# A change to a kernel

A Trainium2 kernel in Tile for eight cores. Each change is traced through the code before it is run; then its result is given, and at the end why.

## The inputs

From the reference program:

~~~python
D_MODEL = 1024
BATCH = 1
SEQ = 512
DEPTH = 1
GRID_W = 64
CTX_LEN = 256
HEAD_DIM = 64
N_HEADS = 16
N_KV_HEADS = 4
GROUP = N_HEADS // N_KV_HEADS
ATTN_W = N_HEADS * HEAD_DIM
KV_W = N_KV_HEADS * HEAD_DIM
WINDOW = 128
ATTN_BLOCK = 128
ATTN_SCALE = HEAD_DIM ** -0.5
ROPE_BASE = 10000.0
ROPE_PAIRS = HEAD_DIM // 4
POOL_WINDOWS = (2, 4, 8, 16)
N_POOL_GROUPS = len(POOL_WINDOWS)
POOL_W = D_MODEL
POOL_GROUP_W = POOL_W // N_POOL_GROUPS
IN_W = ATTN_W + 2 * KV_W + POOL_W + 2 * D_MODEL
SPLIT_POINTS = (ATTN_W, ATTN_W + KV_W, ATTN_W + 2 * KV_W,
                ATTN_W + 2 * KV_W + POOL_W, ATTN_W + 2 * KV_W + POOL_W + D_MODEL)
N_EXPERTS = 32
TOP_K = 4
D_FF = D_MODEL
SWIGLU_ALPHA = 1.702
SWIGLU_LIMIT = 7.0
EXPERT_BLOCK = 128
NORM_EPS = 1e-5
NEG_INF = -1e30
kernel_name = 'hybrid_dit_gqa_pool_moe_block'
_drawn_inputs = setup_float32
def setup_float32(seed: int = 0) -> dict:
    key = jax.random.key(0)
    ks = jax.random.split(key, 24)
    def nrm(k, shape, scale):
        return jax.random.normal(k, shape, jnp.float32) * scale
    D = D_MODEL
    return {
        'x': nrm(ks[0], (BATCH, SEQ, D), 1.0),
        'c': nrm(ks[1], (BATCH, D), 1.0),
        'ctx': nrm(ks[2], (BATCH, CTX_LEN, D), 1.0),
        'c_ctx': nrm(ks[3], (D,), 1.0),
        'w_ada': nrm(ks[4], (DEPTH, D, 6 * D), 0.5 * D ** -0.5),
        'b_ada': nrm(ks[5], (DEPTH, 6 * D), 0.02),
        'norm1_g': 1.0 + nrm(ks[6], (DEPTH, D), 0.02),
        'norm2_g': 1.0 + nrm(ks[7], (DEPTH, D), 0.02),
        'w_in': nrm(ks[8], (DEPTH, D, IN_W), D ** -0.5),
        'b_in': nrm(ks[9], (DEPTH, IN_W), 0.02),
        'attn_sink': nrm(ks[10], (DEPTH, N_HEADS), 0.5),
        'w_pool': nrm(ks[11], (DEPTH, N_POOL_GROUPS, POOL_GROUP_W, POOL_GROUP_W), POOL_GROUP_W ** -0.5),
        'pool_scale': 1.0 + nrm(ks[12], (DEPTH, POOL_W), 0.02),
        'w_attn_br': nrm(ks[13], (DEPTH, ATTN_W, D), ATTN_W ** -0.5),
        'w_pool_br': nrm(ks[14], (DEPTH, POOL_W, D), POOL_W ** -0.5),
        'w_out': nrm(ks[15], (DEPTH, D, D), D ** -0.5),
        'w_router': nrm(ks[16], (DEPTH, D, N_EXPERTS), D ** -0.5),
        'b_router': nrm(ks[17], (DEPTH, N_EXPERTS), 0.01),
        'w_gu': nrm(ks[18], (DEPTH, N_EXPERTS, D, 2 * D_FF), D ** -0.5),
        'b_gu': nrm(ks[19], (DEPTH, N_EXPERTS, 2 * D_FF), 0.02),
        'w_down': nrm(ks[20], (DEPTH, N_EXPERTS, D_FF, D), D_FF ** -0.5),
        'b_down': nrm(ks[21], (DEPTH, N_EXPERTS, D), 0.02),
        'final_g': 1.0 + nrm(ks[22], (D,), 0.02),
    }
def setup_float32(seed=0):
    import zlib
    import numpy as np
    out = dict(_drawn_inputs(seed))
    spreads = {}
    factors = {'ctx': 3.335,
     'norm1_g': 8.0,
     'norm2_g': 19.682,
     'b_in': 6.552,
     'attn_sink': 8.0,
     'pool_scale': 7.963,
     'b_router': 48.84,
     'b_gu': 42.091,
     'b_down': 64.0,
     'final_g': 8.326}
    for name, (base, spread) in spreads.items():
        noise = np.random.default_rng([zlib.crc32(name.encode()), seed]).standard_normal(out[name].shape)
        drawn = base * np.exp(spread * noise) if base else spread * noise
        out[name] = __import__('jax').numpy.asarray(drawn.astype(out[name].dtype))
    for name, factor in factors.items():
        out[name] = (out[name] * factor).astype(out[name].dtype)
    return out
def setup_inputs():
    return {k: jnp.asarray(v).astype(jnp.bfloat16) for k, v in setup_float32(0).items()}
~~~

## The kernel

This version passes the check below. Parts that the changes do not touch are left out, as marked.

~~~python
import numpy as np
import ml_dtypes
import concourse.bass as bass
import concourse.tile as tile
from concourse import mybir
bf = mybir.dt.bfloat16
f32 = mybir.dt.float32
AF = mybir.ActivationFunctionType
ALU = mybir.AluOpType
AX = mybir.AxisListType
CORES8 = ("core_a", "core_b", "hbm")
D = 1024
SEQ = 512
C = 96
NE = 4
SCALE = 64.0 ** -0.5
EPS = 1e-5
WINDOW_NS = 2000
def input_shard_spec():
    return {
        "w_attn_br": (None, None, CORES8),
        "w_pool_br": (None, None, CORES8),
# ... lines 23 to 31 left out
def _consts():
# ... lines 33 to 55 left out
    iota = np.tile(np.arange(C, dtype=np.float32)[None, :], (n, 1))
# ... lines 57 to 59 left out
    for g, w in enumerate((2, 4, 8, 16)):
        h = w // 2
        B = np.zeros((SEQ, SEQ), np.float64)
# ... lines 63 to 66 left out
        BT = B.T
# ... lines 68 to 72 left out
def kernel(tc, ins, outs):
    nc = tc.nc
    V, S, G, T = nc.vector, nc.scalar, nc.gpsimd, nc.tensor
# ... lines 76 to 80 left out
    GROUPS = [list(range(8))]
    SYNC = mybir.DependencyInfo(mybir.DependencyClass.Sync, mybir.DependencyReason.DATA)
    with (
        tc.tile_pool(name="per", bufs=1) as per,
        tc.tile_pool(name="ring", bufs=6) as ring,
        tc.tile_pool(name="ps", bufs=4, space=bass.MemoryType.PSUM) as ps,
        tc.tile_pool(name="ps2", bufs=2, space=bass.MemoryType.PSUM) as ps2,
    ):
        def bank(shape, dt=f32):
            return ps.tile(shape, dt, tag="b", name="b")
        def rsqrt(o, v, tmp):
            yi = o.bitcast(mybir.dt.int32)
            V.tensor_scalar(yi, v.bitcast(mybir.dt.int32), 1, None, ALU.arith_shift_right)
            V.tensor_scalar(yi, yi, -1.0, 1597463007.0, ALU.mult, ALU.add)
            for _ in range(2):
                V.scalar_tensor_tensor(tmp, o, -0.5, o, ALU.mult, ALU.mult)
                V.tensor_tensor(tmp, tmp, v, ALU.mult)
                V.scalar_tensor_tensor(o, tmp, 1.5, o, ALU.add, ALU.mult)
        def bank2(shape, dt=f32):
            return ps2.tile(shape, dt, tag="b2", name="b2")
        CA = per.tile([128, 128 * 5 + C], bf, name="CA")
        ident, ones, ML, MR, US = (CA[:, i * 128:(i + 1) * 128] for i in range(5))
        IOTA = CA[:, 640:640 + C]
        am_all = per.tile([128, 16, 512], bf, name="am_all")
        attn_all, merged_all = am_all[:, 0:8, :], am_all[:, 8:16, :]
        pool_all = per.tile([128, 8, 512], bf, name="pool_all")
        out_all = am_all[0:64].rearrange("p (r h) f -> p r (h f)", h=2)
        modA = per.tile([128, 8, 2, 2], f32, name="modA")
        modB = per.tile([128, 8, 4], f32, name="modB")
        st_all = per.tile([128, 8, 132], f32, name="st_all")
        x1_all = per.tile([128, 8, 64], f32, name="x1_all")
        cols = per.tile([128, 73], f32, name="cols")
        bgu = per.tile([128, 64], f32, name="bgu")
        bdn = per.tile([4, 1024], bf, name="bdn")
        x1T = per.tile([128, 512], f32, name="x1T")
        PW = per.tile([C, NE, 512], bf, name="PW")
        xg = per.tile([128, NE, 8, C], bf, name="xg")
        modx = per.tile([128, 4, 8], f32, name="modx")
        wq = []
        def chained_load(out, in_, ns):
            d = nc.sync.dma_start(out=out, in_=in_)
            after = 0
            for prev, pns in reversed(wq):
                if after >= WINDOW_NS:
                    tc.add_manual_dep(d.ins, prev.ins.name, SYNC, reason="stream window")
                    break
                after += pns
            wq.append((d, ns))
            return d
        nch = [0]
        late_pool = [None]
        def chunk(shape):
            i = nch[0]
            nch[0] += 1
            pool = ring if i < 6 or 14 <= i < 20 else late_pool[0]
            return pool.tile(shape, bf, tag="w", name="w")
        def load_gu(e, qs):
            wg = ins["w_gu"][0, e].rearrange("(k p) f -> p k f", p=128)
            gu = []
            for q in qs:
                w = chunk([128, 2, 2048])
                for h in range(2):
                    for z in range(2):
                        chained_load(w[:, h, z * 1024:(z + 1) * 1024], wg[:, 2 * q + h, z * 1024:(z + 1) * 1024], 795)
                gu.append(w)
            return gu
        def load_dn(e):
            wd = ins["w_down"][0, e].rearrange("(k p) f -> p k f", p=128)
            dn = []
            for q in range(2):
                w = chunk([128, 4, 1024])
                for h in range(4):
                    chained_load(w[:, h, :], wd[:, 4 * q + h, :], 795)
                dn.append(w)
            return dn
        def load_expert(e):
            gu = load_gu(e, range(4))
            return gu, load_dn(e)
# ... lines 159 to 163 left out
        with cc_cm as cc:
            sm = cc.sems
            with tc.tile_pool(name="brp", bufs=1) as br:
                ar_cm = tc.tile_pool(name="early", bufs=1, side="right")
                er = ar_cm.__enter__()
                cx = er.tile([128, 2, 8], bf, name="cx")
                nc.sync.dma_start(out=cx[:, 0, :], in_=ins["c"][0].rearrange("(p k) -> p k", k=8))
                nc.scalar.dma_start(out=cx[:, 1, :], in_=ins["c_ctx"][:].rearrange("(p k) -> p k", k=8))
                wadA = er.tile([128, 8, 256], bf, name="wadA", tag="wadA")
                wada = ins["w_ada"][0].rearrange("(p k) c -> p k c", k=8)
                chained_load(wadA[:], wada[:, :, bass.ds(pid * 256, 256)], 1556)
                rowA = er.tile([56, 128], bf, name="rowA")
# ... lines 176 to 178 left out
                CF = er.tile([128, 1152], f32, name="CF")
                ROT, COS, SIN = CF[:, 0:128], CF[:, 128:640], CF[:, 640:1152]
                xin = er.tile([128, 6, 1024], bf, name="xin", tag="x12")
                rows = er.tile([17, 128], bf, name="rows")
                brow = er.tile([33, 576], bf, name="brow")
                G.memset(brow[:], 0.0)
                brr = er.tile([1, 34], bf, name="brr")
                shr = er.tile([128, 8, 33], bf, name="shr")
                G.memset(shr[:], 0.0)
                V1 = er.tile([128, 6, 65], bf, name="V1")
                V.memset(V1[:, :, 64:65], 1.0)
                KT = er.tile([65, 768], bf, name="KT")
                V.memset(KT[64:65, :], 1.0)
                stdr = er.tile([33, 768], bf, name="stdr")
                V.memset(stdr[:], 0.0)
                onef = br.tile([128, 1], bf, name="onef")
                V.memset(onef[:], 1.0)
# ... lines 196 to 198 left out
                win = er.tile([128, 8, 832], bf, name="win")
                wi = ins["w_in"][0].rearrange("(k p) c -> p k c", p=128)
                ldx = lambda t: chained_load(xin[:, t, :], ins["x"][0, t * 128:(t + 1) * 128, :] if t < 4 else ins["ctx"][0, (t - 4) * 128:(t - 3) * 128, :], 795)
                tiny = lambda o, i_: nc.sync.dma_start(out=o, in_=i_)
                for t in range(4):
                    ldx(t)
                tiny(brow[0:1, 192:256], bin_[0:1, bass.ds(kcol, 64)])
                chained_load(win[:, :, 192:256], wi[:, :, bass.ds(kcol, 64)], 728)
                tiny(brow[0:1, 0:128], bin_[0:1, bass.ds(pid * 128, 128)])
                chained_load(win[:, :, 0:128], wi[:, :, bass.ds(pid * 128, 128)], 1456)
                tiny(brow[0:1, 256:320], bin_[0:1, bass.ds(vcol, 64)])
                chained_load(CF[:, 640:1152], cf_d[:, 640:1152], 800)
                tiny(brow[32:33, 192:256], bin_[0:1, bass.ds(kcol, 64)])
                chained_load(CF[:, 0:640], cf_d[:, 0:640], 1000)
                tiny(brow[32:33, 256:320], bin_[0:1, bass.ds(vcol, 64)])
                ldx(4)
                tiny(brr[:, 0:2], ins["attn_sink"][0:1, :])
                ldx(5)
                tiny(brow[0:1, 320:448], bin_[0:1, bass.ds(pid * 128 + 3584, 128)])
                chained_load(win[:, :, 256:320], wi[:, :, bass.ds(vcol, 64)], 728)
                tiny(brow[0:1, 448:576], bin_[0:1, bass.ds(pid * 128 + 2560, 128)])
                chained_load(win[:, :, 320:576], wi[:, :, bass.ds((pid // 2) * 256 + 1536, 256)], 1589)
                tiny(brr[:, 2:34], ins["b_router"][0:1, :])
                chained_load(win[:, :, 576:704], wi[:, :, bass.ds(pid * 128 + 3584, 128)], 1456)
                tiny(rows[0:8, :], ins["norm2_g"][0].rearrange("(a b) -> a b", b=128))
                chained_load(win[:, :, 704:832], wi[:, :, bass.ds(pid * 128 + 2560, 128)], 1456)
                tiny(rows[8:16, :], ins["final_g"][:].rearrange("(a b) -> a b", b=128))
                tiny(rows[16:17, :], ins["pool_scale"][0:1, :])
                poolB = er.tile([128, 5, 128], bf, name="poolB")
                chained_load(poolB[:].rearrange("p a b -> p (a b)"), cp_d[bass.ds(pid // 2, 1), :, :].rearrange("g p f -> (g p) f"), 496)
                wpool = er.tile([128, 2, 128], bf, name="wpool")
                chained_load(wpool[:], ins["w_pool"][0, 0].rearrange("(a p) d -> p a d", p=128), 364)
                wadB = ring.tile([128, 8, 512], bf, tag="w", name="wadB")
                chained_load(wadB[:], wada[:, :, bass.ds(pid * 512 + 2048, 512)], 3144)
                wab = br.tile([128, 8, 128], bf, name="wab")
                wpb = br.tile([128, 8, 128], bf, name="wpb")
                wout = br.tile([128, 8, 128], bf, name="wout")
                wr = br.tile([128, 8, 32], bf, name="wr")
# ... lines 237 to 239 left out
                gurow = er.tile([64, 128], bf, name="gurow")
                tiny(gurow[:], ins["b_gu"][0].rearrange("e (j p) -> (e j) p", p=128))
                tiny(bdn[:], ins["b_down"][0])
                Wt = [load_expert(0)]
                ET = mybir.EngineType
                ms_cm = tc.manual_schedule(engines={ET.PE, ET.Activation, ET.DVE})
                ms_cm.__enter__()
                wz = er.tile([128, 512], bf, name="wz", tag="raw")
                V.memset(wz[:], 0.0)
                def warm(n):
                    p = bank([128, 512])
                    for _ in range(n):
                        T.matmul(p[:], wz[:, 0:128], wz[:], start=True, stop=True)
                warm(8)
                th = er.tile([128, 16], f32, name="th")
                cflat = cx[:].rearrange("p v k -> p (v k)")
                S.activation(th[:], cflat, AF.Tanh, scale=0.5)
                V.tensor_scalar(th[:], th[:], 0.5, 0.5, ALU.mult, ALU.add)
                scf = er.tile([128, 2, 8], f32, name="scf")
                V.tensor_tensor(scf[:].rearrange("p v k -> p (v k)"), th[:], cflat, ALU.mult)
                sc = er.tile([128, 2, 2, 8], bf, name="sc")
# ... lines 261 to 269 left out
                mA0 = er.tile([128, 2, 2], f32, name="mA0")
                V.tensor_copy(mA0[:], pa[:, :, 0:2])
                mA = er.tile([128, 2, 2], f32, name="mA")
                V.tensor_tensor(mA[:], mA0[:], pa[:, :, 2:4], ALU.add)
                inc = cc.remote_dma_broadcast_einops(modA[:], mA[:], remote_sem=sm[0], repeat="R p a b -> S p R a b")
                ssq = er.tile([128, 6], f32, name="ssq")
                rs1 = er.tile([128, 6], f32, name="rs1")
                rtmp = er.tile([128, 6], f32, name="rtmp")
                std = er.tile([128, 6], bf, name="std")
                rsh = er.tile([128, 2, 6], bf, name="rsh")
                xT = er.tile([128, 8, 768], bf, name="xT")
                jk = er.tile([128, 1024], bf, name="jk", tag="t1")
                rsB = er.tile([128, 768], f32, name="rsB")
                cosr = er.tile([128, 512], f32, name="cosr")
                sinr = er.tile([128, 512], f32, name="sinr")
                gs1 = er.tile([128, 2, 8], f32, name="gs1")
                wc = er.tile([128, 8, 128], bf, name="wc")
                ws = er.tile([128, 8, 320], bf, name="ws", tag="wadA")
                bro = er.tile([33, 576], bf, name="bro")
                def xtrans(t):
                    p = bank([128, 8, 128], bf)
                    for k in range(8):
                        T.transpose(p[:, k, :], xin[:, t, k * 128:(k + 1) * 128], ident)
                    return p
                def xsq(t):
                    S.activation(jk[:], xin[:, t, :], AF.Square, accum_out=ssq[:, t:t + 1])
                def stats_ops(a, b):
                    o, v, tmp = rs1[:, a:b], ssq[:, a:b], rtmp[:, a:b]
                    oi, vi = o.bitcast(mybir.dt.int32), v.bitcast(mybir.dt.int32)
                    ops = [lambda: V.tensor_scalar(v, v, 1.0 / D, EPS, ALU.mult, ALU.add),
                           lambda: V.tensor_scalar(oi, vi, 1, None, ALU.arith_shift_right),
                           lambda: V.tensor_scalar(oi, oi, -1.0, 1597463007.0, ALU.mult, ALU.add)]
                    for _ in range(2):
                        ops += [lambda: V.scalar_tensor_tensor(tmp, o, -0.5, o, ALU.mult, ALU.mult),
                                lambda: V.tensor_tensor(tmp, tmp, v, ALU.mult),
                                lambda: V.scalar_tensor_tensor(o, tmp, 1.5, o, ALU.add, ALU.mult)]
                    ops += [lambda: V.tensor_copy(rsh[:, 0, a:b], o),
                            lambda: V.tensor_tensor(std[:, a:b], v, o, ALU.mult),
                            lambda: V.tensor_tensor(rsh[:, 1, a:b], o, rsh[:, 0, a:b], ALU.subtract)]
                    return ops
                def weave(*lists):
                    lists = [list(l) for l in lists]
                    while any(lists):
                        for l in lists:
                            if l:
                                l.pop(0)()
                def stats_mm(a, b):
                    n = (b - a) * 128
                    prs = bank2([128, 512])
                    pst_ = bank2([33, 512])
                    for t in range(a, b):
                        o = slice((t - a) * 128, (t - a + 1) * 128)
                        T.matmul(pst_[:, o], std[:, t:t + 1].to_broadcast([128, 33]), ident, start=True, stop=True)
                        for j in range(2):
                            T.matmul(prs[:, o], rsh[:, j, t:t + 1].to_broadcast([128, 128]), ident, start=(j == 0), stop=(j == 1))
                    row = 0 if a == 0 else 32
                    S.copy(stdr[row:row + 1, a * 128:b * 128], pst_[row:row + 1, 0:n])
                    S.copy(rsB[:, a * 128:b * 128], prs[:, 0:n])
                    return prs
                mAr = modA[:].rearrange("p r j v -> p v (r j)")
                w5 = win[:].rearrange("p k (c j f) -> p k c j f", j=2, f=16)
                b5 = brow[0:1, :].rearrange("p (c j f) -> p c j f", j=2, f=16)
                for t in range(4):
                    p = xtrans(t)
                    xsq(t)
                    V.tensor_copy(xT[:, :, t * 128:(t + 1) * 128], p[:])
                warm(5)
                cc.wait_inc(sm[0], inc, acquire=[modA[:]])
                V.scalar_tensor_tensor(gs1[:], mAr[:, :, 8:16], 1.0, cols[:, 16:24].unsqueeze(1).to_broadcast([128, 2, 8]), ALU.add, ALU.add)
                for v in range(2):
                    V.tensor_tensor(shr[:, :, 32 * v], mAr[:, v, 0:8], cols[:, 8:16], ALU.add)
                V.tensor_tensor(gs1[:], gs1[:], cols[:, 0:8].unsqueeze(1).to_broadcast([128, 2, 8]), ALU.mult)
                for c_ in range(2):
                    V.tensor_scalar(w5[:, :, 4 + c_, 0, :], w5[:, :, 6 + c_, 1, :], -1.0, None, ALU.mult)
                    V.tensor_copy(w5[:, :, 4 + c_, 1, :], w5[:, :, 6 + c_, 0, :])
                V.tensor_scalar(b5[:, 4:6, 0, :], b5[:, 6:8, 1, :], -1.0, None, ALU.mult)
                V.tensor_copy(b5[:, 4:6, 1, :], b5[:, 6:8, 0, :])
                def scale(lo, hi):
                    return [lambda k=k: V.tensor_scalar(ws[:, k, lo:hi], win[:, k, lo:hi], gs1[:, 0, k:k + 1], None, ALU.mult) for k in range(8)]
                def proj(w, c0, n, lo, hi):
                    p = bank([n, hi - lo])
                    for k in range(8):
                        T.matmul(p[:], w[:, k, c0:c0 + n], xT[:, k, lo:hi], start=(k == 0), stop=False)
                    return p
                def proj_bias(p, b0, n, lo, hi):
                    T.matmul(p[:], bro[:, b0:b0 + n], stdr[:, lo:hi], start=False, stop=True)
                n4 = lambda ap: ap.rearrange("p (n q) -> p n q", n=4)
                Q2 = er.tile([65, 4, 2, 128], bf, name="Q2")
                weave(stats_ops(0, 4), scale(128, 256))
                pk = proj(ws, 128, 128, 0, 512)
                for op in scale(0, 128):
                    op()
                pbr = bank([33, 256])
                for k in range(8):
                    T.matmul(pbr[:], shr[:, k, :], win[:, k, 0:256], start=(k == 0), stop=(k == 7))
                xsq(4)
                prs = stats_mm(0, 4)
                pq = proj(ws, 0, 128, 0, 512)
                V.tensor_tensor(bro[:, 0:256], pbr[:], brow[:, 0:256], ALU.add)
                V.tensor_tensor(sinr[:], SIN, prs[:], ALU.mult)
                G.tensor_tensor(cosr[:], COS, rsB[:, 0:512], ALU.mult)
                proj_bias(pk, 128, 128, 0, 512)
                proj_bias(pq, 0, 128, 0, 512)
                p4 = xtrans(4)
                p5 = xtrans(5)
                raw = er.tile([128, 512], f32, tag="raw", name="raw")
                xsq(5)
                S.copy(raw[:], pq[:])
                t1 = er.tile([128, 512], f32, tag="t1", name="t1")
                t2 = er.tile([128, 512], f32, tag="t2", name="t2")
                V.tensor_tensor(t1[0:64], pk[0:64], sinr[0:64], ALU.mult)
                V.tensor_tensor(t2[0:64], pk[64:128], cosr[64:128], ALU.mult)
                V.tensor_tensor(KT[0:64, 0:512], t1[0:64], t2[0:64], ALU.add)
                rq = bank2([128, 512])
                T.matmul(rq[:], ROT, raw[:], start=True, stop=True)
                t2 = er.tile([128, 512], f32, tag="t2", name="t2")
                V.tensor_tensor(t2[:], pq[:], cosr[:], ALU.mult)
                V.tensor_copy(xT[:, :, 512:640], p4[:])
                V.tensor_copy(xT[:, :, 640:768], p5[:])
                t1 = er.tile([128, 512], f32, tag="t1", name="t1")
                qops = [lambda: V.tensor_tensor(t1[:], rq[:], sinr[:], ALU.mult)]
                for a in range(2):
                    sl = slice(a * 64, a * 64 + 64)
                    qops.append(lambda a=a, sl=sl: V.tensor_tensor(Q2[0:64, :, a, :], n4(t1[sl, :]), n4(t2[sl, :]), ALU.add))
                wcops = [lambda k=k: V.tensor_scalar(wc[:, k, :], win[:, k, 192:320], gs1[:, 1, k:k + 1], None, ALU.mult) for k in range(8)]
                weave(stats_ops(4, 6), wcops + qops)
                pkc = proj(wc, 0, 64, 512, 768)
                for op in scale(256, 320):
                    op()
                pbv = bank([33, 64])
                for k in range(8):
                    T.matmul(pbv[:], shr[:, k, :], win[:, k, 256:320], start=(k == 0), stop=(k == 7))
                V.tensor_tensor(bro[:, 256:320], pbv[:], brow[:, 256:320], ALU.add)
                stats_mm(4, 6)
                proj_bias(pkc, 192, 64, 512, 768)
                V.tensor_tensor(KT[0:64, 512:768], pkc[:], rsB[0:64, 512:768], ALU.mult)
                pb = bank([128, 34])
                T.matmul(pb[:], ones[0:1, :], brr[:], start=True, stop=True)
                nsink = er.tile([128, 2], f32, name="nsink")
                psink = er.tile([128, 2], f32, name="psink")
                brb = br.tile([128, 32], f32, name="brb")
                V.tensor_copy(brb[:], pb[:, 2:34])
                V.tensor_scalar(psink[:], pb[:, 0:2], 1.0 / SCALE, None, ALU.mult)
                V.tensor_scalar(nsink[:], pb[:, 0:2], -1.0 / SCALE, None, ALU.mult)
                un = er.tile([128, 4, 256], bf, name="un")
                def vproj():
                    pvv = bank([128, 6, 64])
                    for t in range(6):
                        w_, c0 = (ws, 256) if t < 4 else (wc, 64)
                        for k in range(8):
                            T.matmul(pvv[:, t, :], xT[:, k, t * 128:(t + 1) * 128], w_[:, k, c0:c0 + 64], start=(k == 0), stop=False)
                        T.matmul(pvv[:, t, :], stdr[:, t * 128:(t + 1) * 128], bro[:, 256:320], start=False, stop=True)
                    return pvv
                def uscale(lo, hi):
                    for k in range(lo, hi):
                        S.activation(win[:, k, 320:576], win[:, k, 320:576], AF.Copy, scale=gs1[:, 0, k:k + 1])
                def uproj(t):
                    p = bank([128, 256])
                    for k in range(8):
                        T.matmul(p[:], xT[:, k, t * 128:(t + 1) * 128], win[:, k, 320:576], start=(k == 0), stop=(k == 7))
                    S.activation(un[:, t, :], p[:], AF.Copy, scale=rs1[:, t:t + 1])
                attn = er.tile([128, 512], bf, name="attn")
                att = {}
                def band(n):
                    return max(n - 1, 0), min(n + 1, 3) + 1
                def pass1(n):
                    lo, hi = band(n)
                    nl = hi - lo
                    H = nl * 64 + 128
                    mx = er.tile([128, 2], f32, tag="mx", name="mx", bufs=2)
                    for a in range(2):
                        s = bank2([128, 2, 512])
                        q = Q2[0:64, n, a, :]
                        if nl == 2:
                            pieces = [(s[:, 0, 0:256], KT[0:64, lo * 128:hi * 128]), (s[:, 1, 0:256], KT[0:64, 512:768])]
                            masks = [(s[:, 0, 128:256], MR)] if n == 0 else [(s[:, 0, 0:128], ML)]
                        else:
                            pieces = [(s[:, 0, 0:320], KT[0:64, lo * 128:lo * 128 + 320]),
                                      (s[:, 1, 64:320], KT[0:64, 512:768]),
                                      (s[:, 1, 0:64], KT[0:64, lo * 128 + 320:hi * 128])]
                            masks = [(s[:, 0, 0:128], ML), (s[:, 0, 256:320], MR[:, 0:64]), (s[:, 1, 0:64], MR[:, 64:128])]
                        for o, kk in pieces:
                            T.matmul(o, q, kk, start=True, stop=False, skip_group_check=True)
                        for o, mm in masks:
                            T.matmul(o, ident, mm, start=False, stop=True, skip_group_check=True)
                        V.tensor_reduce(mx[:, a:a + 1], s[:, :, 0:H], AX.XY, ALU.max)
                    nm = er.tile([128, 2], bf, tag="nm", name="nm", bufs=2)
                    V.scalar_tensor_tensor(nm[:], mx[:], -1.0, nsink[:], ALU.mult, ALU.min)
                    att[n] = nm
                def pass1b(n):
                    nm = att[n]
                    pn = bank([65, 2, 128])
                    for a in range(2):
                        T.matmul(pn[:, a, :], nm[:, a:a + 1].to_broadcast([128, 65]), ident, start=True, stop=True)
                    V.tensor_copy(Q2[64:65, n, :, :], pn[64:65])
                    es = er.tile([128, 2], f32, tag="es", name="es", bufs=2)
                    V.tensor_tensor(es[:], nm[:], psink[:], ALU.add)
                    S.activation(es[:], es[:], AF.Exp, scale=SCALE)
                    att[n] = es
                def pass2(n):
                    lo, hi = band(n)
                    kts = [4, 5] + list(range(lo, hi))
                    PT = er.tile([128, 5, 2, 128], bf, tag="PT", name="PT", bufs=2)
                    q = Q2[:, n, :, :]
                    for g in range(0, len(kts), 2):
                        sub = kts[g:g + 2]
                        p = bank([128, 2, 2, 128])
                        for j, kt in enumerate(sub):
                            masked = kt < 4 and kt != n
                            T.matmul(p[:, j], KT[:, kt * 128:(kt + 1) * 128], q, start=True, stop=not masked, skip_group_check=True)
                            if masked:
                                m_ = MR if kt < n else ML
                                for a in range(2):
                                    T.matmul(p[:, j, a, :], ident, m_, start=False, stop=(a == 1), skip_group_check=True)
                        S.activation(PT[:, g:g + len(sub)], p[:, 0:len(sub)], AF.Exp, scale=SCALE)
                    att[n] = (att[n], PT, kts)
                def pv(n):
                    es, PT, kts = att[n]
                    po = bank([128, 2, 65])
                    for a in range(2):
                        for i, kt in enumerate(kts):
                            T.matmul(po[:, a, :], PT[:, i, a, :], V1[:, kt, :], start=(i == 0), stop=(i == len(kts) - 1))
                    V.tensor_tensor(es[:], es[:], po[:, :, 64], ALU.add)
                    V.reciprocal(es[:], es[:])
                    an = er.tile([128, 2, 64], bf, tag="an", name="an", bufs=2)
                    V.tensor_tensor(an[:], po[:, :, 0:64], es[:].unsqueeze(2).to_broadcast([128, 2, 64]), ALU.mult)
                    att[n] = an
                def fin(n):
                    p = bank([128, 128], bf)
                    T.transpose(p[:], att[n][:].rearrange("p a d -> p (a d)"), ident)
                    V.tensor_copy(attn[:, n * 128:(n + 1) * 128], p[:])
                def send_attn(h):
                    return cc.remote_dma_broadcast_einops(attn_all[:, :, h * 256:(h + 1) * 256], attn[:, h * 256:(h + 1) * 256], remote_sem=sm[2 if h == 0 else 9], repeat="R p f -> S p R f")
                pass1(0)
                pvv = vproj()
                uscale(0, 8)
                pass1b(0)
                pass1(1)
                V.tensor_tensor(V1[:, :, 0:64], pvv[:], rs1[:].unsqueeze(2).to_broadcast([128, 6, 64]), ALU.mult)
                pass2(0)
                pass1b(1)
                pass1(2)
                pv(0)
                pass2(1)
                uproj(0)
                pass1b(2)
                pass1(3)
                fin(0)
                pv(1)
                pass2(2)
                uproj(1)
                pass1b(3)
                fin(1)
                i2 = send_attn(0)
                pv(2)
                pass2(3)
                uproj(2)
                fin(2)
                pv(3)
                uproj(3)
                fin(3)
                i3 = send_attn(1)
                pr2 = bank([128, 17], bf)
                T.transpose(pr2[:], rows[:], ident[0:17, 0:17])
                V.tensor_copy(cols[:, 56:73], pr2[:])
                diff = er.tile([128, 2, 512], bf, name="diff")
                for ct in range(2):
                    p = bank([128, 512])
                    for t in range(4):
                        o = p[:, t * 128:(t + 1) * 128]
                        lst = [(t, 1 if t == 0 else 2 if t == 3 else 0)]
                        if t > 0:
                            lst.append((t - 1, 3))
                        if t < 3:
                            lst.append((t + 1, 4))
                        for i, (src, bi) in enumerate(lst):
                            T.matmul(o, un[:, src, ct * 128:(ct + 1) * 128], poolB[:, bi, :], start=(i == 0), stop=(i == len(lst) - 1), skip_group_check=True)
                    S.copy(diff[:, ct, :], p[:])
                pm = bank([128, 512])
                for ct in range(2):
                    T.matmul(pm[:], wpool[:, ct, :], diff[:, ct, :], start=(ct == 0), stop=(ct == 1))
                pl = er.tile([128, 512], bf, name="pl")
                V.tensor_scalar(pl[:], pm[:], cols[:, 72:73], None, ALU.mult)
                i1 = cc.remote_dma_broadcast_einops(pool_all[:], pl[:], remote_sem=sm[1], repeat="R p f -> S p R f")
                ms_cm.__exit__(None, None, None)
                pbg = bank([33, 256])
                for k in range(8):
                    T.matmul(pbg[:], shr[:, k, :], win[:, k, 576:832], start=(k == 0), stop=(k == 7))
                V.tensor_tensor(bro[:, 320:576], pbg[:], brow[:, 320:576], ALU.add)
                for k in range(8):
                    G.tensor_scalar(win[:, k, 576:832], win[:, k, 576:832], gs1[:, 0, k:k + 1], None, ALU.mult)
                sg = []
                for g, c0 in ((0, 704), (1, 576)):
                    p = proj(win, c0, 128, 0, 512)
                    proj_bias(p, c0 - 256, 128, 0, 512)
                    t_ = br.tile([128, 512], f32, name=f"sg{g}")
                    V.tensor_tensor(t_[:], p[:], rsB[:, 0:512], ALU.mult)
                    S.activation(t_[:], t_[:], AF.Tanh, scale=0.5)
                    V.tensor_scalar(t_[:], t_[:], 0.5, 0.5, ALU.mult, ALU.add)
                    sg.append(t_)
# ... lines 570 to 573 left out
                mB = br.tile([128, 4], f32, name="mB")
                mB0 = br.tile([128, 4], f32, name="mB0")
# ... lines 576 to 578 left out
                xsT = br.tile([128, 512], bf, name="xsT")
                V.tensor_copy(xsT[:], xT[:, bass.ds(pid, 1), 0:512].rearrange("p a b -> p (a b)"))
                pg = bank([128, 64], bf)
                T.transpose(pg[:], gurow[:], ident[0:64, 0:64])
                V.tensor_copy(bgu[:], pg[:])
                ar_cm.__exit__(None, None, None)
                late_cm = tc.tile_pool(name="late", bufs=8, side="right", reuse_waits="tile")
# ... lines 586 to 593 left out
                mg = br.tile([128, 512], bf, name="mg")
                im = []
                for h in range(2):
                    hs = slice(h * 256, (h + 1) * 256)
                    cc.wait_inc(sm[2 if h == 0 else 9], (i2, i3)[h], acquire=[attn_all[:, :, hs]])
                    pa_ = bank([128, 256])
                    for k in range(8):
# ... lines 601 to 606 left out
                my = br.tile([128, 8], f32, name="my")
# ... lines 608 to 610 left out
                shb = br.tile([128, 8, 128], bf, name="shb")
# ... lines 612 to 615 left out
                c0 = br.tile([128, 32], f32, name="c0")
                V.tensor_tensor(c0[:], pc0[:], brb[:], ALU.add)
                sq = br.tile([128, 512], bf, name="sq")
                yh = br.tile([128, 2, 512], bf, name="yh")
                pst = bank([128, 4, 33])
                py = bank([128, 4, 128], bf)
                yn = br.tile([128, 512], bf, name="yn")
                wrl = wr[:, bass.ds(pid, 1), :].rearrange("p a b -> p (a b)")
                wrs = br.tile([128, 32], bf, name="wrs")
                V.tensor_copy(wrs[:], wrl)
                st = br.tile([128, 132], f32, name="st")
                iyn = 0
                for h in range(2):
                    hs = slice(h * 256, (h + 1) * 256)
                    cc.wait_inc(sm[3 if h == 0 else 10], im[h], acquire=[merged_all[:, :, hs]])
                    po_ = bank([128, 256])
                    for k in range(8):
# ... lines 633 to 651 left out
                tot = br.tile([128, 4, 33], f32, name="tot")
                rs2 = br.tile([128, 4], f32, name="rs2")
                vr2 = br.tile([128, 2, 4], f32, name="vr2")
# ... lines 655 to 659 left out
                L = br.tile([128, 4, 32], f32, name="L")
                for t in range(4):
                    V.scalar_tensor_tensor(L[:, t, :], tot[:, t, 0:32], rs2[:, t:t + 1], c0[:], ALU.mult, ALU.add)
                m8 = br.tile([128, 4, 8], f32, name="m8")
                for t in range(4):
                    V.max(m8[:, t, :], L[:, t, :])
                e4 = br.tile([128, 4, 4], f32, name="e4")
                V.tensor_tensor(e4[:], m8[:, :, 0:4], m8[:, :, 0:1].to_broadcast([128, 4, 4]), ALU.subtract)
                S.activation(e4[:], e4[:], AF.Exp)
                den = br.tile([128, 4], f32, name="den")
                V.tensor_reduce(den[:], e4[:], AX.X, ALU.add)
                V.reciprocal(den[:], den[:])
                Lm = br.tile([128, 4, 4], f32, name="Lm")
                V.tensor_copy(Lm[:], L[:, :, bass.ds(pid * 4, 4)])
                mk = br.tile([128, 4, 4], f32, name="mk")
                V.tensor_tensor(mk[:], Lm[:], m8[:, :, 3:4].to_broadcast([128, 4, 4]), ALU.is_ge)
                mkb = br.tile([128, 2, 4, 4], bf, name="mkb")
# ... lines 677 to 683 left out
                pos = br.tile([128, 4, 4], f32, name="pos")
                V.tensor_copy(pos[:], ppos[:])
                ge = br.tile([128, 4, 4], f32, name="ge")
# ... lines 687 to 690 left out
                rk = br.tile([128, 4, 4], f32, name="rk")
                V.tensor_tensor(rk[:], mk[:], rs2[:].unsqueeze(2).to_broadcast([128, 4, 4]), ALU.mult)
                oh = br.tile([128, NE, 4, C], bf, name="oh")
                ow = br.tile([128, NE, 4, C], bf, name="ow")
# ... lines 695 to 713 left out
            with tc.tile_pool(name="work", bufs=2, reuse_waits="tile") as work:
                y = work.tile([C, NE, 1024], bf, name="y", tag="y", bufs=1)
                for e in range(2, NE):
                    Wt.append(load_expert(e))
                sel = work.tile([NE, NE, C], bf, tag="sel", name="sel", bufs=1)
                V.tensor_scalar(sel[:], ident[0:NE, 0:NE].unsqueeze(2).to_broadcast([NE, NE, C]), 2.0, None, ALU.mult)
                yc = work.tile([128, 8, 512], bf, tag="yc", name="yc", bufs=1)
                for e in range(NE):
                    gu, dn = Wt[e]
                    act = work.tile([128, 8, C], bf, tag="act", name="act")
                    xe = xg[:, e]
                    for hf in range(2):
# ... lines 726 to 735 left out
                        g_ = work.tile([128, 4, C], bf, tag="g_", name="g_")
                        l_ = work.tile([128, 4, C], bf, tag="l_", name="l_")
                        t_ = work.tile([128, 4, C], bf, tag="t_", name="t_")
# ... lines 739 to 771 left out
                x2 = work.tile([128, 8, 64], f32, tag="x2", name="x2", bufs=1)
                V.tensor_tensor(x2[:], pf[:].rearrange("p (k t) -> p k t", k=8), x1_all[:], ALU.add)
                sq2 = work.tile([128, 8, 64], bf, tag="sq2", name="sq2", bufs=1)
# ... lines 775 to 778 left out
                r3 = work.tile([128, 64], f32, tag="r3", name="r3", bufs=1)
                vr3 = work.tile([128, 2, 64], f32, tag="vr3", name="vr3", bufs=1)
                V.tensor_scalar(vr3[:, 0], pss[:], 1.0 / D, EPS, ALU.mult, ALU.add)
                rsqrt(r3[:], vr3[:, 0], vr3[:, 1])
                xf = work.tile([128, 8, 64], f32, tag="xf", name="xf", bufs=1)
                V.tensor_tensor(xf[:], x2[:], cols[:, 64:72].unsqueeze(2).to_broadcast([128, 8, 64]), ALU.mult)
                xo = work.tile([128, 8, 64], bf, tag="xo", name="xo", bufs=1)
# ... lines 786 to 789 left out
                zo = work.tile([64, 1024], bf, tag="zo", name="zo", bufs=1)
# ... lines 791 to 797 left out
~~~

## The check

Each version is built for the chip and then run in the instruction-level simulator with its race detector on. The run must end, and the outputs must be finite and agree with the reference within bounds. A version can fail by a data race, a semaphore race, a deadlock, NaN or inf, wrong values, a read of memory that it has not written, or a refusal by the build. The simulator fills memory that was never written with NaN and refuses most reads of bytes that still belong to an earlier tile. Tile gives a tile its slot at its first write; tiles of one tag take their slots in the order in which the code first writes them, while other ready work may be reordered; a deadlock over slots is found when the kernel is built. The race detector takes semaphore waits and drains, with what follows from them, as order. Queue order serves between TensorE's matmuls and transposes, except in the row-tile case below; on another engine it does not order a compute instruction's write after an earlier compute instruction's read, whatever the distance. It also counts as data races, when nothing orders them, two engines on one PSUM bank and 32-partition quadrant, reads included; two matmuls from different row tiles of one tiling mode into one bank and quadrant; and two Pool instructions in which different Q7 cores both read or both write the same 16 partitions, the cores being counted from each operand's start partition. A wait on an engine's compute instruction covers its earlier compute instructions. Most reads of SBUF or PSUM bytes last written under another tensor's name are refused, padding included.

## Change 1, to the kernel above

~~~diff
--- before.py
+++ after.py
@@ -244,7 +244,7 @@
                 ET = mybir.EngineType
                 ms_cm = tc.manual_schedule(engines={ET.PE, ET.Activation, ET.DVE})
                 ms_cm.__enter__()
-                wz = er.tile([128, 512], bf, name="wz", tag="raw")
+                wz = er.tile([128, 512], bf, name="wz")
                 V.memset(wz[:], 0.0)
                 def warm(n):
                     p = bank([128, 512])
@@ -356,50 +356,50 @@
                 n4 = lambda ap: ap.rearrange("p (n q) -> p n q", n=4)
                 Q2 = er.tile([65, 4, 2, 128], bf, name="Q2")
                 weave(stats_ops(0, 4), scale(128, 256))
+                pbr = bank([33, 256])
+                for k in range(8):
+                    T.matmul(pbr[:], shr[:, k, :], win[:, k, 0:256], start=(k == 0), stop=(k == 7))
                 pk = proj(ws, 128, 128, 0, 512)
                 for op in scale(0, 128):
                     op()
-                pbr = bank([33, 256])
-                for k in range(8):
-                    T.matmul(pbr[:], shr[:, k, :], win[:, k, 0:256], start=(k == 0), stop=(k == 7))
+                V.tensor_tensor(bro[:, 0:256], pbr[:], brow[:, 0:256], ALU.add)
                 xsq(4)
                 prs = stats_mm(0, 4)
+                xsq(5)
+                p4 = xtrans(4)
+                proj_bias(pk, 128, 128, 0, 512)
+                p5 = xtrans(5)
                 pq = proj(ws, 0, 128, 0, 512)
-                V.tensor_tensor(bro[:, 0:256], pbr[:], brow[:, 0:256], ALU.add)
-                V.tensor_tensor(sinr[:], SIN, prs[:], ALU.mult)
-                G.tensor_tensor(cosr[:], COS, rsB[:, 0:512], ALU.mult)
-                proj_bias(pk, 128, 128, 0, 512)
                 proj_bias(pq, 0, 128, 0, 512)
-                p4 = xtrans(4)
-                p5 = xtrans(5)
+                pbv = bank2([33, 64])
+                for k in range(8):
+                    T.matmul(pbv[:], shr[:, k, :], win[:, k, 256:320], start=(k == 0), stop=(k == 7))
+                for k in range(8):
+                    G.tensor_scalar(wc[:, k, :], win[:, k, 192:320], gs1[:, 1, k:k + 1], None, ALU.mult)
+                S.copy(xT[:, :, 512:640], p4[:])
+                S.copy(xT[:, :, 640:768], p5[:])
                 raw = er.tile([128, 512], f32, tag="raw", name="raw")
-                xsq(5)
                 S.copy(raw[:], pq[:])
                 t1 = er.tile([128, 512], f32, tag="t1", name="t1")
                 t2 = er.tile([128, 512], f32, tag="t2", name="t2")
-                V.tensor_tensor(t1[0:64], pk[0:64], sinr[0:64], ALU.mult)
-                V.tensor_tensor(t2[0:64], pk[64:128], cosr[64:128], ALU.mult)
-                V.tensor_tensor(KT[0:64, 0:512], t1[0:64], t2[0:64], ALU.add)
+                kops = [lambda: V.tensor_tensor(sinr[:], SIN, prs[:], ALU.mult),
+                        lambda: V.tensor_tensor(cosr[:], COS, prs[:], ALU.mult),
+                        lambda: V.tensor_tensor(t1[0:64], pk[0:64], sinr[0:64], ALU.mult),
+                        lambda: V.tensor_tensor(t2[0:64], pk[64:128], cosr[64:128], ALU.mult),
+                        lambda: V.tensor_tensor(KT[0:64, 0:512], t1[0:64], t2[0:64], ALU.add),
+                        lambda: V.tensor_tensor(bro[:, 256:320], pbv[:], brow[:, 256:320], ALU.add)]
+                weave(stats_ops(4, 6)[:6], kops)
                 rq = bank2([128, 512])
                 T.matmul(rq[:], ROT, raw[:], start=True, stop=True)
+                t1 = er.tile([128, 512], f32, tag="t1", name="t1")
                 t2 = er.tile([128, 512], f32, tag="t2", name="t2")
-                V.tensor_tensor(t2[:], pq[:], cosr[:], ALU.mult)
-                V.tensor_copy(xT[:, :, 512:640], p4[:])
-                V.tensor_copy(xT[:, :, 640:768], p5[:])
-                t1 = er.tile([128, 512], f32, tag="t1", name="t1")
-                qops = [lambda: V.tensor_tensor(t1[:], rq[:], sinr[:], ALU.mult)]
+                qops = [lambda: V.tensor_tensor(t2[:], pq[:], cosr[:], ALU.mult),
+                        lambda: V.tensor_tensor(t1[:], rq[:], sinr[:], ALU.mult)]
                 for a in range(2):
                     sl = slice(a * 64, a * 64 + 64)
                     qops.append(lambda a=a, sl=sl: V.tensor_tensor(Q2[0:64, :, a, :], n4(t1[sl, :]), n4(t2[sl, :]), ALU.add))
-                wcops = [lambda k=k: V.tensor_scalar(wc[:, k, :], win[:, k, 192:320], gs1[:, 1, k:k + 1], None, ALU.mult) for k in range(8)]
-                weave(stats_ops(4, 6), wcops + qops)
+                weave(stats_ops(4, 6)[6:], qops)
                 pkc = proj(wc, 0, 64, 512, 768)
-                for op in scale(256, 320):
-                    op()
-                pbv = bank([33, 64])
-                for k in range(8):
-                    T.matmul(pbv[:], shr[:, k, :], win[:, k, 256:320], start=(k == 0), stop=(k == 7))
-                V.tensor_tensor(bro[:, 256:320], pbv[:], brow[:, 256:320], ALU.add)
                 stats_mm(4, 6)
                 proj_bias(pkc, 192, 64, 512, 768)
                 V.tensor_tensor(KT[0:64, 512:768], pkc[:], rsB[0:64, 512:768], ALU.mult)
@@ -412,22 +412,23 @@
                 V.tensor_scalar(psink[:], pb[:, 0:2], 1.0 / SCALE, None, ALU.mult)
                 V.tensor_scalar(nsink[:], pb[:, 0:2], -1.0 / SCALE, None, ALU.mult)
                 un = er.tile([128, 4, 256], bf, name="un")
-                def vproj():
-                    pvv = bank([128, 6, 64])
-                    for t in range(6):
-                        w_, c0 = (ws, 256) if t < 4 else (wc, 64)
+                for k in range(8):
+                    S.activation(win[:, k, 256:576], win[:, k, 256:576], AF.Copy, scale=gs1[:, 0, k:k + 1])
+                def vcproj():
+                    p = bank([128, 2, 64])
+                    for t in (4, 5):
                         for k in range(8):
-                            T.matmul(pvv[:, t, :], xT[:, k, t * 128:(t + 1) * 128], w_[:, k, c0:c0 + 64], start=(k == 0), stop=False)
-                        T.matmul(pvv[:, t, :], stdr[:, t * 128:(t + 1) * 128], bro[:, 256:320], start=False, stop=True)
-                    return pvv
-                def uscale(lo, hi):
-                    for k in range(lo, hi):
-                        S.activation(win[:, k, 320:576], win[:, k, 320:576], AF.Copy, scale=gs1[:, 0, k:k + 1])
-                def uproj(t):
-                    p = bank([128, 256])
-                    for k in range(8):
-                        T.matmul(p[:], xT[:, k, t * 128:(t + 1) * 128], win[:, k, 320:576], start=(k == 0), stop=(k == 7))
-                    S.activation(un[:, t, :], p[:], AF.Copy, scale=rs1[:, t:t + 1])
+                            T.matmul(p[:, t - 4, :], xT[:, k, t * 128:(t + 1) * 128], wc[:, k, 64:128], start=(k == 0), stop=False)
+                        T.matmul(p[:, t - 4, :], stdr[:, t * 128:(t + 1) * 128], bro[:, 256:320], start=False, stop=True)
+                    V.tensor_tensor(V1[:, 4:6, 0:64], p[:], rs1[:, 4:6].unsqueeze(2).to_broadcast([128, 2, 64]), ALU.mult)
+                def vuproj(t):
+                    p = bank([128, 320])
+                    T.matmul(p[:], xT[:, 0, t * 128:(t + 1) * 128], win[:, 0, 256:576], start=True, stop=False)
+                    T.matmul(p[:, 0:64], stdr[:, t * 128:(t + 1) * 128], bro[:, 256:320], start=False, stop=False)
+                    for k in range(1, 8):
+                        T.matmul(p[:], xT[:, k, t * 128:(t + 1) * 128], win[:, k, 256:576], start=False, stop=(k == 7))
+                    V.tensor_scalar(V1[:, t, 0:64], p[:, 0:64], rs1[:, t:t + 1], None, ALU.mult)
+                    S.activation(un[:, t, :], p[:, 64:320], AF.Copy, scale=rs1[:, t:t + 1])
                 attn = er.tile([128, 512], bf, name="attn")
                 att = {}
                 def band(n):
@@ -501,32 +502,31 @@
                 def send_attn(h):
                     return cc.remote_dma_broadcast_einops(attn_all[:, :, h * 256:(h + 1) * 256], attn[:, h * 256:(h + 1) * 256], remote_sem=sm[2 if h == 0 else 9], repeat="R p f -> S p R f")
                 pass1(0)
-                pvv = vproj()
-                uscale(0, 8)
+                vcproj()
                 pass1b(0)
+                vuproj(0)
                 pass1(1)
-                V.tensor_tensor(V1[:, :, 0:64], pvv[:], rs1[:].unsqueeze(2).to_broadcast([128, 6, 64]), ALU.mult)
                 pass2(0)
+                vuproj(1)
                 pass1b(1)
+                pv(0)
                 pass1(2)
-                pv(0)
                 pass2(1)
-                uproj(0)
+                fin(0)
+                vuproj(2)
                 pass1b(2)
+                pv(1)
                 pass1(3)
-                fin(0)
-                pv(1)
                 pass2(2)
-                uproj(1)
-                pass1b(3)
                 fin(1)
                 i2 = send_attn(0)
+                vuproj(3)
+                pass1b(3)
                 pv(2)
                 pass2(3)
-                uproj(2)
                 fin(2)
                 pv(3)
-                uproj(3)
+                warm(1)
                 fin(3)
                 i3 = send_attn(1)
                 pr2 = bank([128, 17], bf)
~~~

### Trace

**1. Hunks, in order.**
- `wz`: loses `tag="raw"` and gets its own 1024-byte slot in `er`.
- Projections: `pbr` moves before `pk`. `p4` and `p5` move before `pq`, and `xsq(5)` moves earlier. `pbv` moves into tag `b2`. `wc` scaling moves to Pool, and the `xT` context copies move to ScalarE. `cosr` moves to VectorE, reading `prs`. `stats_ops(4, 6)` is split at 6. `scale(256, 320)` goes.
- Values: `win[:, k, 256:576]` is scaled in place. `vcproj` and `vuproj` replace `vproj`, `uscale` and `uproj`.
- Attention: the calls are reordered and `warm(1)` is added.

**2. Space for `wz`.** The addition is 1024 B, so the printed tiles are summed, rounded to 32 B.
- `per`: 1472+16384+8192+256+4224+2048+320+256+2048+2048+4096+6144+128 = 47616.
- `ring`: 6×8192 = 49152.
- `er` before: the large items are `win` 13312, `xin` and `xT` 12288 each, `wadA` 5120, two `PT` 5120, `CF` 4608, `rsB` 3072. With the rest it is about 86944.
- `br`: `oh` and `ow` 6144, three weights 6144, `sg` 4096, the rest to about 27840.

The sum is 211552, and with `wz` 212576. The Trainium skill's SBUF page gives 224 KiB less 16 KiB of DMA scratch, about 208 KiB. The printed tiles fit by 416 B. Left-out lines may hold more tiles, so the total cannot be completed. This is a real risk of refusal, but no printed line proves one.

**3. Does a late reader of `wz` meet another tile's bytes?** `raw` is written by `S.copy(raw[:], pq[:])`, and under the old tag it would have taken `wz`'s slot. `warm(1)` now reads `wz` after that. The separate tag keeps `V.memset(wz[:], 0.0)` intact.

**4. Tag `b`, four slots.** Call them 0 to 3: `pbr` 0, `pk` 1, `p4` 2, `p5` 3. `pq` is fifth and needs one of these four released, for instance `pbr`. Its reader `V.tensor_tensor(bro[:, 0:256], pbr[:], ...)` follows only `scale(0, 128)` on VectorE and needs nothing from `pq`. `pkc` needs a further slot. `pk`'s two readers are in `kops`, `p4` and `p5` are read by ScalarE copies, and all precede `pkc`. No cycle.

**5. Tag `b2`, two slots.** `prs` and `pst_` fill both, and `pbv` is third. `pst_` is freed by the `stdr` copy on ScalarE. Should `pbv` wait for `prs` instead, its readers are the `rsB` copy and the first two `kops`, while `pbv`'s reader is the sixth, so VectorE reaches the freeing reads first. `rq` then waits for a read already in `kops`. `stats_mm(4, 6)` needs both slots. `pbv` was read in `kops` and `rq` in `qops`, ahead of it. Closed.

**6. Split statistics.** The list has 3+3+3+3 = 12 operations. `[:6]` takes the variance, the two seed operations and the first refinement. `[6:]` takes the second refinement and the three `rsh`/`std` writes. Calling `stats_ops` twice only builds lambdas, so `v * 1/D + EPS` executes once. Both squares, `xsq(4)` and `xsq(5)`, precede it. `std[:, 4:6]` is written before `stats_mm(4, 6)`.

**7. Late-bound names.** `kops` lambdas name `t1` and `t2`. They run inside `weave` before the second `t1 = er.tile(...)`, so they use the first pair. `qops` runs after the second pair exists. `jk` shares tag `t1`, and its last use, `xsq(5)`, comes before the first write of `t1`.

**8. In-place scaling of `win` 256:576.** Which readers want unscaled values? `pbv` reads 256:320 and the Pool loop reads 192:320. Both are coded before `S.activation(win[:, k, 256:576], ...)`, and Tile's dependency tracking waits on both readers across engines. `pbg` reads 576:832, outside the range. No reader of `ws` 256:320 remains, so the dropped scale is harmless.

**9. New operands.** Pool reads and writes only `win`, `gs1` and `wc` in SBUF from partition 0, so each core keeps its own partitions. `cosr` has one PSUM tensor, `prs`. The ScalarE copies read bf16 from PSUM and write SBUF. `bro` addition takes `[33, 64]` on all three operands. ScalarE and VectorE both read `prs`, and Tile serialises this pair of two engines on one bank of one tile.

**10. `vuproj` accumulation.** `p` is 320×4 = 1280 B, one bank. The k=0 matmul starts over all 320 columns, setting their bits. The bias matmul on 0:64 has `start=False` and adds. k=1 adds on all columns, and k=7 adds with `stop=True` over all 320. The sum is right by the PSUM page's rule. Would the group check dislike the partial-width matmul, which lacks `skip_group_check`? It lies inside an open group, and the final stop covers every column. `pass1` leaves some columns without a stop, which this tile does not. The Trainium skill does not say more about that check. K=33 against K=128 is a different tiling mode, not another row tile of one mode.

**11. Value meaning.** `V1[:, t]` for t<4 is (x·scaled w + std·bias)·`rs1`, as before. `vcproj` uses `wc[:, k, 64:128]`, which is `win` 256:320 with the context gain. `un` takes columns 64:320, which are `win` 320:576.

**12. Call order.** `pv(0)` needs V1 0, 1, 4, 5; `vuproj(0)`, `vuproj(1)` and `vcproj` precede it. `pv(1)` needs 2, and `vuproj(2)` precedes it. `pv(2)` and `pv(3)` need 3, and `vuproj(3)` precedes both. Each `pass1b(n)` follows `pass1(n)`, and each `pass2(n)` follows `pass1b(n)`.

**13. Two-deep tags.** `es` for n=2 needs `pv(0)` done, and for n=3 `pv(1)`; both are earlier in code. `PT` 2 needs `pv(0)` and `PT` 3 needs `pv(1)`. `nm` 2 needs `pass1b(0)` and `nm` 3 `pass1b(1)`. `an` 2 needs `fin(0)` and `an` 3 `fin(1)`. All hold. `warm(1)` takes a `b` slot with no reader, so its own matmul frees it.

**14. Sends.** `send_attn(0)` follows `fin(0)` and `fin(1)`, which write columns 0:256. `send_attn(1)` follows `fin(3)`. Semaphore indices and counts are unchanged.

**15. Weighing.** No ordering, value or slot fault was found. The riskiest new access is the in-place scaling of `win` 256:320, closed by `pbv` and the `wc` loop being coded first. The remaining doubts are a build refusal for space, since the printed tiles leave only a few hundred bytes, and the group check. The forecast is a pass, with refusal as the main alternative.

Verdict before the run: it passes the check (chance of passing: 68 in 100).

### Result

The version passed the check.

## Why change 1 passed

A near version deadlocked:

~~~text
concourse.bass_interp.DeadlockException: Deadlock detected!
Tile raw_470 (needed by I-471, InstTensorCopy from kernel.py::382) is waiting for a slot of tag 'raw' (without tag= or offset=, a tile's tag is its name) of pool 'early' (bufs=1); all of that tag's slots are held by wz_237.
Tile w_230 (needed by I-231, InstDMACopy from kernel.py::121) is waiting for a slot of tag 'w' (without tag= or offset=, a tile's tag is its name) of pool 'ring' (bufs=6); all of that tag's slots are held by w_205, w_210, w_215, w_220, w_225, wadB_192.
If the tiles on a line above must be live at the same time, raise bufs= for their tag or give some of them another tag.
[cut]
~~~

From that version to this one:

~~~diff
--- before.py
+++ after.py
@@ -245,5 +245,5 @@
                 ms_cm = tc.manual_schedule(engines={ET.PE, ET.Activation, ET.DVE})
                 ms_cm.__enter__()
-                wz = er.tile([128, 512], bf, name="wz", tag="raw")
+                wz = er.tile([128, 512], bf, name="wz")
                 V.memset(wz[:], 0.0)
                 def warm(n):
~~~

The riskiest place is `warm(1)`, coded between `pv(3)` and `fin(3)`. Its matmuls read `wz[:, 0:128]` and `wz[:]`, so `wz` stays live until then. Much earlier the kernel writes `S.copy(raw[:], pq[:])`. With `wz = er.tile([128, 512], bf, name="wz")` the two tiles have different tags and never compete for a slot.

The near version differs only in `tag="raw"` on `wz`. Pool `early` has `bufs=1`, so the tag has one slot. Tile releases a slot after every accessor of its tile. `raw` therefore waits for the late matmul of `warm(1)`, while that matmul sits behind attention work that needs `raw`, through `T.matmul(rq[:], ROT, raw[:], ...)` and `Q2`. The engines' order is fixed by `tc.manual_schedule`.

The message says this: `raw_470` waits for tag 'raw', held by `wz_237`. Its `ring` line, with five `w` tiles and `wadB_192` holding six slots, is likely a consequence: `wadB_192` is released only after its own reader, whose lines are left out.

The kernel before the change shared the tag safely because its last `warm` call, `warm(5)`, came before `raw`'s first write. The rule comes from the message and from Tile's slot allocation.

On a chip. No chip run of this version is shown, and a pass in the simulator leaves that open.

The trace in hindsight. Step 3 decided it: it alone pairs `warm(1)` with the separate tag. Its mechanism is false. It says `raw` "would have taken `wz`'s slot". Under the shared tag, `raw` waits for that slot for ever, and no memset bytes are at risk.

Step 2: "The printed tiles fit by 416 B" rests on a sum 32 B too high and on a limit taken as exactly 212992. The printed `br` tiles sum to 27808, which gives 212544 with `wz` and leaves about 300 B of about 212,800. Its total also rested on left-out lines.

Step 15 names the in-place scaling of `win` as the riskiest access, although the near version failed at `wz`.

The pass settles both open doubts for this build: space, and the group check on the partial-width matmul in step 10.

To carry over. When a late reader is added to a tile that shares a `bufs=1` tag, check whether the tag's next tile is first written before that reader, and whether the reader's engine must first do work that depends on that next tile.
